# Half-height PE transposes for attention probabilities and rotary q/k, with the turn, retention and PV steps rescheduled and some moved to other PSUM banks

A Trainium2 kernel in raw Bass, reviewed for correctness before it was run.

## The reference

~~~python
import math
import jax, jax.numpy as jnp
from jax import lax
import numpy as np
D_MODEL = 1024
BATCH = 1
SEQ = 256
DEPTH = 1
RET_HEADS = 4
RET_QK_DIM = 64
RET_V_DIM = 128
RET_CHUNK = 128
RET_WIDTH = RET_HEADS * RET_V_DIM
MOBA_HEADS = 8
MOBA_HEAD_DIM = 64
MOBA_WIDTH = MOBA_HEADS * MOBA_HEAD_DIM
MOBA_BLOCK = 256
MOBA_TOPK = 3
MOBA_QBLOCK = 64
REL_BUCKETS = 32
REL_MAX_DIST = 128
D_FF = -(-8 * D_MODEL // (3 * 256)) * 256
MIX_WIDTH = RET_WIDTH + MOBA_WIDTH
IN_COLS = 2 * RET_HEADS * RET_QK_DIM + 2 * RET_WIDTH + 3 * MOBA_WIDTH
EPS = 1e-6
ROPE_BASE = 10000.0
kernel_name = "hybrid_retention_moba_sandwich_block"
def rmsnorm(x, g):
    xf = x.astype(jnp.float32)
    y = xf * lax.rsqrt(jnp.mean(xf * xf, axis=-1, keepdims=True) + EPS)
    return (y * g.astype(jnp.float32)).astype(x.dtype)
def head_rmsnorm(x):
    xf = x.astype(jnp.float32)
    return (xf * lax.rsqrt(jnp.mean(xf * xf, axis=-1, keepdims=True) + EPS)).astype(x.dtype)
def rotary(x):
    s, d = x.shape[1], x.shape[-1]
    half = d // 2
    inv_freq = ROPE_BASE ** (-jnp.arange(half, dtype=jnp.float32) / half)
    ang = jnp.arange(s, dtype=jnp.float32)[:, None] * inv_freq[None, :]
    cos = jnp.cos(ang)[None, :, None, :]
    sin = jnp.sin(ang)[None, :, None, :]
    xf = x.astype(jnp.float32)
    x1, x2 = xf[..., :half], xf[..., half:]
    return jnp.concatenate([x1 * cos - x2 * sin, x2 * cos + x1 * sin], axis=-1).astype(x.dtype)
def t5_bucket(rel):
    n = jnp.maximum(rel, 0)
    max_exact = REL_BUCKETS // 2
    is_small = n < max_exact
    nf = jnp.maximum(n, 1).astype(jnp.float32)
    large = max_exact + (jnp.log(nf / max_exact) / math.log(REL_MAX_DIST / max_exact)
                         * (REL_BUCKETS - max_exact)).astype(jnp.int32)
    large = jnp.minimum(large, REL_BUCKETS - 1)
    return jnp.where(is_small, n, large)
def retention(q, k, v):
    b, s, h, dk = q.shape
    dv = v.shape[-1]
    c = RET_CHUNK
    n = s // c
    def to_chunks(t):
        return t.astype(jnp.float32).reshape(b, n, c, h, t.shape[-1]).transpose(1, 0, 3, 2, 4)
    qc, kc, vc = to_chunks(q), to_chunks(k), to_chunks(v)
    log_gamma = jnp.log1p(-jnp.exp(jnp.linspace(math.log(1.0 / 32), math.log(1.0 / 512), RET_HEADS)))
    log_gamma = log_gamma.astype(jnp.float32)
    idx = jnp.arange(c, dtype=jnp.float32)
    diff = idx[:, None] - idx[None, :]
    intra_decay = jnp.where(diff >= 0, jnp.exp(jnp.maximum(diff, 0.0)[None] * log_gamma[:, None, None]), 0.0)
    q_decay = jnp.exp((idx + 1.0)[None, :] * log_gamma[:, None])
    k_decay = jnp.exp((c - 1.0 - idx)[None, :] * log_gamma[:, None])
    chunk_decay = jnp.exp(c * log_gamma)
    def step(state, inp):
        qi, ki, vi = inp
        scores = jnp.einsum('bhid,bhjd->bhij', qi, ki) * intra_decay[None]
        o = jnp.einsum('bhij,bhje->bhie', scores, vi)
        o = o + jnp.einsum('bhid,bhde->bhie', qi * q_decay[None, :, :, None], state)
        new_state = state * chunk_decay[None, :, None, None] + jnp.einsum(
            'bhjd,bhje->bhde', ki * k_decay[None, :, :, None], vi)
        return new_state, o
    state0 = jnp.zeros((b, h, dk, dv), jnp.float32)
    _, o = lax.scan(step, state0, (qc, kc, vc))
    return o.transpose(1, 0, 3, 2, 4).reshape(b, s, h, dv).astype(v.dtype)
def moba_attention(q, k, v, rel_bias):
    b, s, h, d = q.shape
    bs = MOBA_BLOCK
    nb = -(-s // bs)
    sp = nb * bs
    pad = sp - s
    def prep(t):
        return jnp.pad(t, ((0, 0), (0, pad), (0, 0), (0, 0))).transpose(0, 2, 1, 3)
    q, k, v = prep(q), prep(k), prep(v)
    kb = k.reshape(b, h, nb, bs, d)
    vb = v.reshape(b, h, nb, bs, d)
    k_mean = jnp.mean(kb.astype(jnp.float32), axis=3)
    gate = jnp.einsum('bhsd,bhnd->bhsn', q.astype(jnp.float32), k_mean)
    q_blk = jnp.arange(sp) // bs
    fully_past = jnp.arange(nb)[None, :] < q_blk[:, None]
    gate = jnp.where(fully_past[None, None], gate, -jnp.inf)
    topk = min(MOBA_TOPK, nb)
    vals, sel = lax.top_k(gate, topk)
    valid = jnp.isfinite(vals)
    sel = jnp.where(valid, sel, 0)
    bias_t = rel_bias.T.astype(jnp.float32)
    scale = d ** -0.5
    bi = jnp.arange(b)[:, None, None, None]
    hi = jnp.arange(h)[None, :, None, None]
    kidx = jnp.arange(bs)
    def query_block(start):
        qs = lax.dynamic_slice_in_dim(q, start, MOBA_QBLOCK, axis=2)
        sel_b = lax.dynamic_slice_in_dim(sel, start, MOBA_QBLOCK, axis=2)
        valid_b = lax.dynamic_slice_in_dim(valid, start, MOBA_QBLOCK, axis=2)
        qp = start + jnp.arange(MOBA_QBLOCK)
        k_sel = kb[bi, hi, sel_b]
        v_sel = vb[bi, hi, sel_b]
        s_sel = jnp.einsum('bhqd,bhqnkd->bhqnk', qs, k_sel).astype(jnp.float32) * scale
        kp_sel = sel_b[..., None] * bs + kidx
        bias_sel = bias_t[hi[..., None], t5_bucket(qp[None, None, :, None, None] - kp_sel)]
        s_sel = jnp.where(valid_b[..., None], s_sel + bias_sel, -jnp.inf)
        own = start // bs
        k_own = lax.dynamic_index_in_dim(kb, own, axis=2, keepdims=False)
        v_own = lax.dynamic_index_in_dim(vb, own, axis=2, keepdims=False)
        s_own = jnp.einsum('bhqd,bhkd->bhqk', qs, k_own).astype(jnp.float32) * scale
        rel_own = qp[:, None] - (own * bs + kidx)[None, :]
        bias_own = bias_t[:, t5_bucket(rel_own)]
        s_own = jnp.where(rel_own[None, None] >= 0, s_own + bias_own[None], -jnp.inf)
        logits = jnp.concatenate([s_sel.reshape(b, h, MOBA_QBLOCK, topk * bs), s_own], axis=-1)
        p = jax.nn.softmax(logits, axis=-1).astype(v.dtype)
        p_sel = p[..., :topk * bs].reshape(b, h, MOBA_QBLOCK, topk, bs)
        p_own = p[..., topk * bs:]
        return (jnp.einsum('bhqnk,bhqnkd->bhqd', p_sel, v_sel)
                + jnp.einsum('bhqk,bhkd->bhqd', p_own, v_own))
    starts = jnp.arange(sp // MOBA_QBLOCK) * MOBA_QBLOCK
    o = lax.map(query_block, starts)
    o = o.transpose(1, 2, 0, 3, 4).reshape(b, h, sp, d)[:, :, :s]
    return o.transpose(0, 2, 1, 3)
def setup_inputs(seed: int = 0) -> dict:
    key = jax.random.key(seed)
    ks = jax.random.split(key, 12)
    f32 = jnp.float32
    def w(k, shape, fan_in):
        return jax.random.normal(k, shape, f32) * fan_in ** -0.5
    def gain(k):
        return 1.0 + 0.02 * jax.random.normal(k, (DEPTH, D_MODEL), f32)
    return {
        "x": jax.random.normal(ks[0], (BATCH, SEQ, D_MODEL), f32),
        "w_in": w(ks[1], (DEPTH, D_MODEL, IN_COLS), D_MODEL),
        "w_out": w(ks[2], (DEPTH, MIX_WIDTH, D_MODEL), MIX_WIDTH),
        "pre_mix_norm": gain(ks[3]),
        "post_mix_norm": gain(ks[4]),
        "pre_ffn_norm": gain(ks[5]),
        "post_ffn_norm": gain(ks[6]),
        "rel_bias": 0.5 * jax.random.normal(ks[7], (REL_BUCKETS, MOBA_HEADS), f32),
        "w_gate": w(ks[8], (DEPTH, D_MODEL, D_FF), D_MODEL),
        "w_up": w(ks[9], (DEPTH, D_MODEL, D_FF), D_MODEL),
        "w_down": w(ks[10], (DEPTH, D_FF, D_MODEL), D_FF),
    }
def reference(x, w_in, w_out, pre_mix_norm, post_mix_norm, pre_ffn_norm, post_ffn_norm,
              rel_bias, w_gate, w_up, w_down):
    b, s, _ = x.shape
    sizes = [RET_HEADS * RET_QK_DIM, RET_HEADS * RET_QK_DIM, RET_WIDTH, RET_WIDTH,
             MOBA_WIDTH, MOBA_WIDTH, MOBA_WIDTH]
    split_at = np.cumsum(sizes)[:-1].tolist()
    for layer in range(DEPTH):
        h = rmsnorm(x, pre_mix_norm[layer])
        proj = h @ w_in[layer]
        rq, rk, rv, rg, mq, mk, mv = jnp.split(proj, split_at, axis=-1)
        rq = rotary(rq.reshape(b, s, RET_HEADS, RET_QK_DIM))
        rk = rotary(rk.reshape(b, s, RET_HEADS, RET_QK_DIM)) * (RET_QK_DIM ** -0.5)
        rv = rv.reshape(b, s, RET_HEADS, RET_V_DIM)
        ret = head_rmsnorm(retention(rq, rk, rv)).reshape(b, s, RET_WIDTH)
        ret = jax.nn.silu(rg) * ret
        moba = moba_attention(mq.reshape(b, s, MOBA_HEADS, MOBA_HEAD_DIM),
                              mk.reshape(b, s, MOBA_HEADS, MOBA_HEAD_DIM),
                              mv.reshape(b, s, MOBA_HEADS, MOBA_HEAD_DIM),
                              rel_bias).reshape(b, s, MOBA_WIDTH)
        mix = jnp.concatenate([ret, moba], axis=-1) @ w_out[layer]
        x = x + rmsnorm(mix, post_mix_norm[layer])
        h = rmsnorm(x, pre_ffn_norm[layer])
        f = (jax.nn.silu(h @ w_gate[layer]) * (h @ w_up[layer])) @ w_down[layer]
        x = x + rmsnorm(f, post_ffn_norm[layer])
    return x
_drawn_inputs = setup_inputs
def setup_inputs(seed=0):
    import zlib
    import numpy as np
    out = dict(_drawn_inputs(seed))
    spreads = {}
    factors = {'post_mix_norm': 3.484, 'pre_ffn_norm': 3.235, 'post_ffn_norm': 4.753}
    for name, (base, spread) in spreads.items():
        noise = np.random.default_rng([zlib.crc32(name.encode()), seed]).standard_normal(out[name].shape)
        drawn = base * np.exp(spread * noise) if base else spread * noise
        out[name] = __import__('jax').numpy.asarray(drawn.astype(out[name].dtype))
    for name, factor in factors.items():
        out[name] = (out[name] * factor).astype(out[name].dtype)
    return out
~~~

## The kernel before

This version passed the check below.

Parts that the change does not touch are left out, as marked.

~~~python
import math
from contextlib import ExitStack
import numpy as np
import concourse.bass as bass
from concourse import mybir
F32 = mybir.dt.float32
F32R = mybir.dt.float32r
BF16 = mybir.dt.bfloat16
ALU = mybir.AluOpType
ACT = mybir.ActivationFunctionType
AX_X = mybir.AxisListType.X
P = 128
D = 1024
S = 256
NT = S // P
NK = D // P
RH, RD, RV = 4, 64, 128
MH, MD = 8, 64
MB = MH * MD // P
IN_COLS = 2 * RH * RD + 2 * RH * RV + 3 * MH * MD
DFF = -(-8 * D // (3 * 256)) * 256
EPS = 1e-6
BUCKETS, MAX_DIST = 32, 128
CW = 512
UNIT = 1024
RQK_COL, RV_COL, RG_COL, MQ_COL, MK_COL, MV_COL = range(6)
ORDER = [MQ_COL, MK_COL, MV_COL, RQK_COL, RV_COL, RG_COL]
NG = IN_COLS // CW
UPG = NK * CW // UNIT
KPU = UNIT // CW
N_IN = NG * UPG
WOUT_K = [4, 5, 6, 7, 0, 1, 2, 3]
N_OUT = len(WOUT_K)
FG = 256
NF = DFF // FG
GU = NK * 2 * FG // UNIT
DN = FG * D // (P * UNIT)
PER = GU + DN
RAW = 6
RING = 8
DRING = 4
HALVED = 4
WARM = 10
LEAD = 4
LO_UNITS = {15: [], 16: [], 17: [], 18: [19, 20, 21], 19: [22, 23]}
MASKED = 1e30
REV = 2 * P + S // 2
Q_T, K_T, S0, RQK_T = 6, 9, 10, 18
RS_U = 20
RPV_SLOT = {21: [0, 1], 22: [2, 3]}
FOURS = [10, 14]
EVAC = [15, 19]
EVAC_LO = [19, 20]
XG_U = 22
def backwards(ap):
    *outer, (step, n) = [list(d) for d in ap.ap]
    return bass.AP(ap.tensor, ap.offset + (n - 1) * step, [*outer, [-step, n]])
def hybrid_layer(nc, xt, x, g_post_mix, g_pre_ffn, g_post_ffn, rel_bias,
                 w_in, w_out, w_gu, w_dn, ident_c, rope_c, decay_c, bucket_c, bias_row, out):
    with ExitStack() as ctx:
        def sb(name, shape, dt=F32, scope=ctx):
            return scope.enter_context(nc.sbuf_tensor(name, shape, dt))
        def sem(name):
            return ctx.enter_context(nc.semaphore(name))
        raw = sb("raw", [P, RAW, UNIT])
# ... lines 66 to 68 left out
        a_lo = sb("a_lo", [P, NK, S], F32R)
        m_hi = sb("m_hi", [P, NK, S], F32R)
        m_lo = sb("m_lo", [P, NK, S], F32R)
        xs = sb("xs", [P, NT, D])
        xg = sb("xg", [P, NT, D])
# ... lines 74 to 77 left out
        v = xg[:, 0, :].rearrange("p (t c) -> p t c", c=CW)
        ident = sb("ident", [P, P])
        ms = sb("ms", [P, 4, NT, 2])
        va = sb("va", [P, 4, NT])
# ... lines 82 to 86 left out
        RET_ = 4
        FACTORS = [(what, t) for what in (X_, RET_, MIX_, X1_, F_) for t in range(NT)]
# ... lines 89 to 127 left out
        bank01 = ctx.enter_context(nc.psum_tensor("bank01", [P, 2, CW], F32))
        bank23 = ctx.enter_context(nc.psum_tensor("bank23", [P, 2, CW], F32))
        bank45 = ctx.enter_context(nc.psum_tensor("bank45", [P, 2, CW], F32))
        bank67 = ctx.enter_context(nc.psum_tensor("bank67", [P, 2, CW], F32))
# ... lines 132 to 224 left out
        res_ready = sem("res_ready")
        out_stored = sem("out_stored")
        def gu_n(g, s):
            return N_IN + N_OUT + GU + PER * (g - 1) + s
        def dn_n(g, j):
            if isinstance(g, int) and g == NF - 1:
                return N_IN + N_OUT + GU + PER * g + j
            return N_IN + N_OUT + GU + PER * g + GU + j
        assert PER == RAW
        def score_bank(h):
            n, j = divmod(h, 4)
            return (pj[1 - n] if j < 2 else wk)[:, j % 2, :]
        def turn_bank(h):
            return [wk[:, 0, :], wk[:, 1, :], po[:, 1, :], wk[:, 0, :]][h % 4]
        def po_heads(j):
            return po[:, j, :].rearrange("p (n i) -> p n i", i=P)
        def turned_heads(m, j):
            return m[:, 4 + 2 * j:6 + 2 * j, :].rearrange("p b (t i) -> p (b t) i", i=P)
        def gain(k):
            return xT[:, k:k + 1]
        def x_block(k):
            return xT[:, NK + k * S:NK + (k + 1) * S]
        def wait_x_block(eng, k):
            if k == 0:
                eng.wait_ge(xt_first, 16)
            elif k == 1 or k % KPU == 0:
                eng.wait_ge(xt_loaded[k // KPU], 16)
        def wait_raw(eng, n, rounds=0):
            eng.wait_ge(raw_loaded[n % RAW], 16 * rounds + 16 * (n // RAW + 1))
        def wait_factor(eng, what, t):
            eng.wait_ge(rstd_ready, FACTORS.index((what, t)) + 1)
        def wait_projection(eng, group, t):
            if t == 0:
# ... lines 258 to 277 left out
        def _(sp):
            def load(n, slot, src):
                if not (isinstance(n, int) and n < RAW):
                    sp.wait_ge(lo_ready, n - RAW + 1)
                sp.dma_start(raw[:, slot, :], src).then_inc(raw_loaded[slot], 16)
            def load_x(k0, k1, done):
                a, b = (NK + k0 * S if k0 else 0), NK + k1 * S
                sp.dma_start(xT[:, a:b], xt[:, a:b]).then_inc(done, 16)
            for n in range(N_IN):
                if 5 <= n < 5 + NT:
                    sp.dma_start(xs[:, n - 5, :], x[(n - 5) * P:(n - 4) * P, :]).then_inc(x_loaded[n - 5], 16)
                if n == 6:
                    sp.dma_start(ident[:, :], ident_c).then_inc(ident_loaded, 16)
                if n < HALVED:
                    for i in range(KPU):
# ... lines 293 to 305 left out
                if n == 15:
                    sp.dma_start(decay[:, :, :], decay_c).then_inc(decay_loaded, 16)
                if n == 16:
                    sp.dma_start(gp[:, :], g_pre_ffn.broadcast_to([P, D])).then_inc(gp_loaded, 16)
# ... lines 310 to 337 left out
        def _(pool):
            def factor(i):
# ... lines 340 to 342 left out
                pool.wait_ge(var_ready, i + 1)
                pool.tensor_tensor(dst, src, half[:, 0:src.shape[1]], ALU.pow).then_inc(rstd_ready, 1)
            pool.memset(rel[BUCKETS:BUCKETS + 1, :], 1.0).then_inc(rel_one, 1)
            pool.wait_ge(rel_one, 1)
            pool.memset(half[:, :], -0.5).then_inc(half_ready, 1)
            pool.wait_ge(half_ready, 1)
            pool.wait_ge(brow_ready, 1)
# ... lines 350 to 369 left out
        def _(act):
            def hi_in(n):
                wait_raw(act, n)
                if n >= RING:
                    act.wait_ge(w_used, n - RING + 1)
                act.activation(w_hi[:, n % RING, :], raw[:, n % RAW, :], ACT.Copy).then_inc(hi_ready, 1)
            squared = [0]
            def squares(what, t, c, src):
                if squared[0]:
                    act.wait_ge(sq_done, squared[0])
# ... lines 380 to 384 left out
            act.wait_ge(half_ready, 1)
            act.activation(warm[:, :], half[:, :], ACT.Copy).then_inc(warmed, 1)
            for i in range(NK // KPU):
                for k in range(KPU * i, KPU * (i + 1)):
# ... lines 389 to 396 left out
                    wait_x_block(act, k)
                    act.activation(a_hi[:, k, :], x_block(k), ACT.Copy, scale=gain(k)).then_inc(x_hi, 1)
            def rows_out(dst, group, scale, done):
                for t in range(NT):
                    wait_projection(act, group, t)
                    act.activation(dst[:, t, :], pj[group % 2][:, t, :], ACT.Copy,
                                   scale=scale(t)).then_inc(done, 1)
            def turned_out(dst, src, turned, done, order=lambda ap: ap):
                for t in range(NT):
                    act.wait_ge(turned, t + 1)
                    act.activation(dst[:, :, t * P:(t + 1) * P],
                                   order(src[:, t, :].rearrange("p (b i) -> p b i", i=P)), ACT.Copy
                                   ).then_inc(done, 1)
            def r_x(t):
                return rstd[:, X_, t:t + 1]
            for u in range(N_IN):
                if u in EVAC:
                    j = EVAC.index(u)
                    act.wait_ge(pv_done, 4 * j + 4)
                    act.activation(turned_heads(m_hi, j), backwards(po_heads(j)), ACT.Copy
                                   ).then_inc(ahead_hi, 1)
                for h in range(u - 1 - S0, u + 3 - S0) if u - 1 in FOURS else ():
                    act.wait_ge(l_ready, h + 1)
                    for t, (a, b) in enumerate([(0, P), (P, 3 * P)]):
                        act.activation(pr[:, h % 4, a:b], pr[:, h % 4, a:b], ACT.Exp,
                                       bias=lmin[:, t, h:h + 1], scale=-1.0,
                                       accum_out=esum[:, t, h:h + 1]).then_inc(p_ready, 1)
                if u == Q_T + 1:
                    turned_out(qT, wk, q_turned, qT_ready, order=backwards)
                if u == K_T + 1:
                    act.wait_ge(k_turned, 1)
                    act.activation(kT[:, :, 0:P], wk[:, 0, :].rearrange("p (b i) -> p b i", i=P), ACT.Copy
                                   ).then_inc(kT_ready, 1)
                for i in range(2):
                    for h in (u - 3 - i - S0 + 2 * i, u - 2 - i - S0 + 2 * i) if u - 3 - i in FOURS else ():
                        act.wait_ge(pt_done, h + 1)
                        if h >= 4:
                            act.wait_ge(pv_done, h - 3)
                        act.activation(pT[:, h % 4, :], turn_bank(h)[:, 0:3 * P], ACT.Copy).then_inc(pT_ready, 1)
                if u == UPG:
                    act.wait_ge(nq_ready, 1)
                    wait_factor(act, X_, NT - 1)
                    rows_out(qn, 0, lambda t: nq[:, t:t + 1], q_nat)
                if u == 2 * UPG:
                    rows_out(kn, 1, r_x, k_nat)
                if u == 3 * UPG:
                    rows_out(v, 2, r_x, v_nat)
                hi_in(u + LEAD)
                if u == 0:
                    act.wait_ge(brow_done, 1)
                    act.activation(brow[:, :], wk[0:MH, 0, 0:REV], ACT.Copy).then_inc(brow_ready, 1)
                if u < NT:
                    act.wait_ge(w_used, 1)
                    act.wait_ge(x_loaded[u], 16)
                    for c in range(2):
                        squares(X_, u, c, xs[:, u, c * CW:(c + 1) * CW])
                if u == RQK_T + 1:
                    for t in range(NT):
                        act.wait_ge(r_turned, t + 1)
                        src = bank23[:, t, :].rearrange("p (b i) -> p b i", i=P)
                        toks = slice(t * P, (t + 1) * P)
                        act.activation(rqk[:, 0:RH, toks], src, ACT.Copy).then_inc(rT_ready, 1)
                if u == 5 * UPG:
                    rows_out(rv, 4, r_x, rv_nat)
                if u == XG_U + 1:
                    act.wait_ge(ro_done, RH)
                    for t in range(NT):
                        act.activation(ret[:, t, :], ro[:, t, :], ACT.Square, scale=1.0 / math.sqrt(RV)
                                       ).then_inc(sq4_done, 1)
            for t in range(NT):
                wait_projection(act, NG - 1, t)
                act.activation(gate[:, t, :], pj[1][:, t, :], ACT.Silu, scale=r_x(t)).then_inc(gate_ready, 1)
            for n in range(N_IN + LEAD, N_IN + N_OUT):
                hi_in(n)
            for t, b in ((0, 1), (1, 0)):
                act.wait_ge(mix_turned, t + 1)
                act.activation(m_hi[:, 0:4, t * P:(t + 1) * P],
                               wk[:, b, :].rearrange("p (b i) -> p b i", i=P), ACT.Copy
                               ).then_inc(mhi_ready, 1)
            for s in range(GU):
# ... lines 477 to 480 left out
            def a_hi_part(t, c):
                act.wait_ge(hg_turned, 2 * t + c + 1)
                act.activation(a_hi[:, 4 * c:4 * c + 4, t * P:(t + 1) * P],
                               ph[:, c, :].rearrange("p (b i) -> p b i", i=P), ACT.Copy
                               ).then_inc(ahi_ready, 1)
            def x1_squares(t):
# ... lines 487 to 495 left out
            def hi_gu(g, s, g0):
# ... lines 497 to 499 left out
                act.wait_ge(w_used, N_IN + N_OUT + GU * g + s - RING + 1)
                act.activation(w_hi[:, a0 % RING, :], raw[:, n0 % RAW, :], ACT.Copy).then_inc(hi_ready, 1)
            def hi_dn(g, j, g0):
                n0 = dn_n(g0, j)
# ... lines 504 to 514 left out
            def h_hi_part(g, t):
# ... lines 516 to 518 left out
                act.activation(h_hi[:, t, :, :], pt(g)[:, t, 0:FG].rearrange("p (b i) -> p b i", i=P),
                               ACT.Copy).then_inc(hhi_ready[t], 1)
            def group(g, g0, more=True):
                if g0 > 1:
                    h_hi_part(g - 1, 1)
# ... lines 524 to 563 left out
        def _(dve):
            steps = [0]
            def small(ins):
                steps[0] += 1
                ins.then_inc(stat, 1)
                dve.wait_ge(stat, steps[0])
            def lo_in(n):
                dve.wait_ge(hi_ready, n + 1)
                dve.tensor_tensor(w_lo[:, n % RING, :], raw[:, n % RAW, :],
                                  w_hi[:, n % RING, :].bitcast(F32), ALU.subtract).then_inc(lo_ready, 1)
            def factor(what, t, squared):
                dve.wait_ge(sq_done, squared)
                dve.tensor_scalar(va[:, what, t:t + 1], ms[:, what, t, 0:1], ms[:, what, t, 1:2], EPS,
                                  ALU.add, ALU.add).then_inc(var_ready, 1)
            for i in range(NK // KPU):
                for k in range(KPU * i, KPU * (i + 1)):
                    if i < HALVED:
                        cols = slice(k % KPU * CW, (k % KPU + 1) * CW)
                        dve.wait_ge(hi_half if k % KPU == 0 else hi_ready, i + 1)
                        dve.tensor_tensor(w_lo[:, i, cols], raw[:, i, cols], w_hi[:, i, cols].bitcast(F32),
                                          ALU.subtract).then_inc(lo_half if k % KPU == 0 else lo_ready, 1)
                    wait_x_block(dve, k)
                    dve.wait_ge(x_hi, k + 1)
                    dve.scalar_tensor_tensor(out=a_lo[:, k, :], in0=x_block(k), scalar=gain(k),
                                             in1=a_hi[:, k, :].bitcast(F32), op0=ALU.mult,
                                             op1=ALU.subtract).then_inc(x_lo, 1)
            def rotary(t):
                half = RD // 2
                r = rstd[:, X_, t:t + 1]
                src = pj[1][:, t, :].rearrange("p (n d) -> p n d", d=half)
                halves = pj[1][:, t, :].rearrange("p (n a d) -> p n a d", a=2, d=half)
                turned = rot_b[:, :].rearrange("p (n a d) -> p n a d", a=2, d=half)
                def table(i, n):
                    return rope[:, t, i:i + 1, :].broadcast_to([P, n, half])
                wait_projection(dve, 3, t)
                dve.scalar_tensor_tensor(out=rot[:, t, :].rearrange("p (n d) -> p n d", d=half), in0=src,
                                         scalar=r, in1=table(0, 4 * RH), op0=ALU.mult, op1=ALU.mult)
                dve.scalar_tensor_tensor(out=turned[:, :, 0, :], in0=halves[:, :, 1, :], scalar=r,
                                         in1=table(2, 2 * RH), op0=ALU.mult, op1=ALU.mult)
                small(dve.scalar_tensor_tensor(out=turned[:, :, 1, :], in0=halves[:, :, 0, :], scalar=r,
                                               in1=table(1, 2 * RH), op0=ALU.mult, op1=ALU.mult))
                dve.tensor_tensor(rot[:, t, :], rot[:, t, :], rot_b[:, :], ALU.add).then_inc(rot_ready, 1)
                dve.wait_ge(rot_ready, t + 1)
            def logits(h):
                dve.wait_ge(s_done, h + 1)
                if h >= 4:
                    dve.wait_ge(pt_done, h - 3)
                for t, (a, b) in enumerate([(0, P), (P, 3 * P)]):
                    ins = dve.tensor_tensor_reduce(out=pr[:, h % 4, a:b], in0=score_bank(h)[:, a:b],
                                                   in1=bias[:, h, P - t * P:S], scale=1.0,
                                                   scalar=3.0e38, op0=ALU.add, op1=ALU.min,
                                                   accum_out=lmin[:, t, h:h + 1])
                ins.then_inc(l_ready, 1)
            for u in range(N_IN):
                if u == K_T:
                    dve.wait_ge(k_turned, NT)
                    dve.tensor_copy(kT[:, :, P:S], wk[:, 1, :].rearrange("p (b i) -> p b i", i=P)
                                    ).then_inc(kT_odd, 1)
                if u - 1 in FOURS:
                    if u == S0 + 1:
                        dve.wait_ge(bias_loaded, 16)
                    for h in range(u - 1 - S0, u + 3 - S0):
                        logits(h)
                scaled_heads = ((u - 1 - S0, u - S0) if u - 1 in FOURS else
                                (u - S0, u + 1 - S0) if u - 2 in FOURS else ())
                for h in scaled_heads:
                    dve.wait_ge(p_ready, NT * (h + 1))
                    small(dve.reciprocal(erec[:, :, h:h + 1], esum[:, :, h:h + 1]))
                    for t, (a, b) in enumerate([(0, P), (P, 3 * P)]):
                        dve.tensor_scalar(pr[:, h % 4, a:b], pr[:, h % 4, a:b], erec[:, t, h:h + 1], None,
                                          ALU.mult).then_inc(pn_ready, 1)
                if u == 4 * UPG:
                    dve.wait_ge(rope_loaded, 16)
                    rotary(0)
                if u == 4 * UPG + 1:
                    rotary(1)
                if u <= RS_U:
                    for n in LO_UNITS.get(u, [u + LEAD]):
                        lo_in(n)
                if u < NT:
                    factor(X_, u, 2 * u + 2)
                if u == NT:
                    wait_factor(dve, X_, NT - 1)
                    dve.tensor_scalar(nq[:, :], rstd[:, X_, :], -1.0 / math.sqrt(MD), None, ALU.mult
                                      ).then_inc(nq_ready, 1)
                for h in range(RH) if u == RS_U + 1 else ():
                    if h == 0:
                        dve.wait_ge(decay_loaded, 16)
                    dve.wait_ge(rs_done, h + 1)
                    dve.tensor_tensor(rs[:, h, :], [wk, po][h // 2][:, h % 2, 0:3 * P], decay[:, h, :],
                                      ALU.mult).then_inc(rs_ready, 1)
                if u > RS_U:
                    lo_in(u + LEAD)
                if u in EVAC_LO:
                    j = EVAC_LO.index(u)
                    dve.wait_ge(ahead_hi, j + 1)
                    dve.tensor_tensor(turned_heads(m_lo, j), backwards(po_heads(j)),
                                      turned_heads(m_hi, j).bitcast(F32), ALU.subtract
                                      ).then_inc(ahead_lo, 1)
                if u == XG_U:
                    dve.wait_ge(gp_loaded, 16)
                    dve.wait_ge(pv_done, MH)
                    for t in range(NT):
                        dve.wait_ge(x_loaded[t], 16)
                        dve.tensor_tensor(xg[:, t, :], xs[:, t, :], gp[:, :], ALU.mult
                                          ).then_inc(xg_ready, 1)
                if u == XG_U + 1:
                    for t in range(NT):
                        dve.wait_ge(sq4_done, t + 1)
                        small(dve.tensor_reduce(rms4[:, t, :],
                                                ret[:, t, :].rearrange("p (h e) -> p h e", e=RV),
# ... lines 675 to 677 left out
                    for t in range(NT):
                        wait_factor(dve, RET_, t)
                        dve.tensor_tensor(ret[:, t, :].rearrange("p (h e) -> p h e", e=RV),
                                          ro[:, t, :].rearrange("p (h e) -> p h e", e=RV),
                                          rs4[:, t, :].unsqueeze(2).broadcast_to([P, RH, RV]),
                                          ALU.mult).then_inc(ret_ready, 1)
            for t in range(NT):
# ... lines 685 to 738 left out
            def lo_gu(g, s, g0):
# ... lines 740 to 742 left out
                dve.tensor_tensor(w_lo[:, slot, :], raw[:, n0 % RAW, :], w_hi[:, slot, :].bitcast(F32),
                                  ALU.subtract).then_inc(lo_ready, 1)
            def lo_dn(g, j, g0):
                n0 = dn_n(g0, j)
                slot = (DN * g0 + j) % DRING
                dve.wait_ge(hi_ready, dn_n(g, j) + 1)
                dve.tensor_tensor(d_lo[:, slot, :], raw[:, n0 % RAW, :], d_hi[:, slot, :].bitcast(F32),
                                  ALU.subtract).then_inc(lo_ready, 1)
            def hidden(g, t):
                dve.wait_ge(sil_ready[t], g + 1)
# ... lines 753 to 757 left out
            def h_lo_part(g, t):
                dve.wait_ge(hhi_ready[t], g + 1)
                dve.tensor_tensor(h_lo[:, t, :, :], pt(g)[:, t, 0:FG].rearrange("p (b i) -> p b i", i=P),
                                  h_hi[:, t, :, :].bitcast(F32), ALU.subtract).then_inc(hlo_ready[t], 1)
            def group(g, g0, more=True):
                if g0 > 1:
                    h_lo_part(g - 1, 1)
# ... lines 765 to 804 left out
            for t in range(NT):
                for c in range(2):
                    cols = slice(c * CW, (c + 1) * CW)
                    if c == 0:
                        dve.wait_ge(sq_done, 13 + 2 * t)
# ... lines 810 to 815 left out
                for c in range(2):
                    cols = slice(c * CW, (c + 1) * CW)
                    dve.scalar_tensor_tensor(out=res[:, t, cols], in0=res[:, t, cols],
                                             scalar=rstd[:, F_, t:t + 1], in1=xs[:, t, cols],
                                             op0=ALU.mult, op1=ALU.add).then_inc(res_ready, 1)
        @block.tensor
        def _(pe):
            def product(acc, hi, lo, wh, wl, first, last):
                pe.matmul(acc, hi, wh, start=first, stop=False)
                pe.matmul(acc, hi, wl, start=False, stop=False)
                return pe.matmul(acc, lo, wh, start=False, stop=last)
            def tile(t):
                return slice(t * P, (t + 1) * P)
            def turn(dst, src, blocks, done):
                for b in range(blocks):
                    ins = pe.transpose(dst[:, b * P:(b + 1) * P], src[:, b * P:(b + 1) * P], ident[:, :])
                ins.then_inc(done, 1)
            ones = nc.const_aps.tensor(1.0, (P, CW), BF16)
            for _ in range(WARM):
                pe.matmul(bank67[:, 0, :], ones[:, 0:P], ones, start=True, stop=True)
            def bias_row_product():
                pe.wait_ge(rel_one, 1)
                pe.wait_ge(rel_loaded, 32)
                pe.matmul(wk[0:MH, 0, 0:REV], rel[:, :], bucket[:, :], start=True, stop=True
                          ).then_inc(brow_done, 1)
            def first_unit(u):
                for i in range(KPU):
                    k, cols = KPU * u + i, slice(i * CW, (i + 1) * CW)
                    pe.wait_ge(hi_half if i == 0 else hi_ready, u + 1)
                    pe.wait_ge(x_hi, k + 1)
                    for t in range(NT):
                        pe.matmul(pj[0][:, t, :], a_hi[:, k, tile(t)], w_hi[:, u, cols],
                                  start=(k == 0), stop=False)
                    pe.wait_ge(lo_half if i == 0 else lo_ready, u + 1)
                    for t in range(NT):
                        pe.matmul(pj[0][:, t, :], a_hi[:, k, tile(t)], w_lo[:, u, cols],
                                  start=False, stop=False)
                    pe.wait_ge(x_lo, k + 1)
                    for t in range(NT):
                        ins = pe.matmul(pj[0][:, t, :], a_lo[:, k, tile(t)], w_hi[:, u, cols],
                                        start=False, stop=(k == NK - 1))
                        if t == 0 and k == NK - 1:
                            ins.then_inc(proj_done, 1)
                    if k == 0:
                        bias_row_product()
                ins.then_inc(w_used, 1)
            for u in range(N_IN):
                g, s = divmod(u, UPG)
                if u < HALVED:
                    first_unit(u)
                else:
                    pe.wait_ge(lo_ready, u + 1)
                for t in range(0 if u < HALVED else NT):
                    if s == 0:
                        if g == 2:
                            pe.wait_ge(q_nat, t + 1)
                        if g == 3:
                            pe.wait_ge(l_ready, 2)
                        if g == 4:
                            pe.wait_ge(l_ready, 6)
                        if g == 5:
                            pe.wait_ge(rT_ready, t + 1)
                    for i in range(KPU):
                        k = KPU * s + i
                        if g == 0 and t == 0:
                            pe.wait_ge(x_lo, k + 1)
                        ins = product(pj[g % 2][:, t, :], a_hi[:, k, tile(t)], a_lo[:, k, tile(t)],
                                      w_hi[:, u % RING, i * CW:(i + 1) * CW],
                                      w_lo[:, u % RING, i * CW:(i + 1) * CW],
                                      first=(k == 0), last=(k == NK - 1))
                    if s == UPG - 1 and t == 0:
                        ins.then_inc(proj_done, 1)
                if u >= HALVED:
                    ins.then_inc(w_used, 1)
                if u == Q_T:
                    pe.wait_ge(ident_loaded, 16)
                    pe.wait_ge(brow_ready, 1)
                    for t in range(NT):
                        pe.wait_ge(q_nat, t + 1)
                        turn(wk[:, t, :], qn[:, t, :], MB, q_turned)
                if u == K_T:
                    for t in range(NT):
                        pe.wait_ge(k_nat, t + 1)
                        pe.wait_ge(qT_ready, t + 1)
                        turn(wk[:, t, :], kn[:, t, :], MB, k_turned)
                if u in FOURS:
                    n = FOURS.index(u)
                    pe.wait_ge(kT_ready, 1)
                    pe.wait_ge(kT_odd, 1)
                    if n == 1:
                        pe.wait_ge(pT_ready, 4)
                    for b in (2 * n, 2 * n + 1):
                        for t, keys in enumerate([slice(0, P), slice(0, S)]):
                            cols = slice(t * P, (2 * t + 1) * P)
                            for odd in range(2):
                                rows = slice(64 * odd, 64 * odd + 64)
                                ins = pe.matmul(score_bank(2 * b + odd)[:, cols], qT[rows, b, tile(t)],
                                                kT[rows, b, keys], start=True, stop=True)
                                if t == 1:
                                    ins.then_inc(s_done, 1)
                for i in range(2):
                    for h in (u - 2 - i - S0 + 2 * i, u - 1 - i - S0 + 2 * i) if u - 2 - i in FOURS else ():
                        if i == 0:
                            pe.wait_ge(l_ready, h // 4 * 4 + 4)
                        elif h % 4 == 3:
                            pe.wait_ge(pT_ready, h - 2)
                        pe.wait_ge(pn_ready, NT * (h + 1))
                        turn(turn_bank(h), pr[:, h % 4, :], 3, pt_done)
                if u - 4 in FOURS:
                    n = FOURS.index(u - 4)
                    if n == 0:
                        pe.wait_ge(v_nat, NT)
                    pe.wait_ge(pT_ready, 4 * n + 4)
                    for b in (2 * n, 2 * n + 1):
                        for t in range(NT):
                            for odd in range(2):
                                rows = slice(64 * odd, 64 * odd + 64)
                                h = 2 * b + odd
                                ins = pe.matmul(po[rows, n, b % 2 * S + t * P:(b % 2 + 1) * S],
                                                v[:, t, h * MD:(h + 1) * MD], pT[:, h % 4, 2 * t * P:(t + 2) * P],
                                                start=(t == 0), stop=(t == 1))
                                if t == 1:
                                    ins.then_inc(pv_done, 1)
                if u == RQK_T:
                    for t in range(NT):
                        pe.wait_ge(rot_ready, t + 1)
                        turn(bank23[:, t, :], rot[:, t, :], 4, r_turned)
                if u == RS_U:
                    pe.wait_ge(rT_ready, NT)
                    pe.wait_ge(pT_ready, MH)
                    for b in range(RH // 2):
                        if b == 1:
                            pe.wait_ge(ahead_lo, 2)
                        for t, toks in enumerate([slice(0, S), slice(P, S)]):
                            for odd in range(2):
                                rows = slice(64 * odd, 64 * odd + 64)
                                ins = pe.matmul([wk, po][b][:, odd, 2 * t * P:(2 + t) * P],
                                                rqk[rows, RH // 2 + b, tile(t)], rqk[rows, b, toks],
                                                start=True, stop=True)
                                if t == 1:
                                    ins.then_inc(rs_done, 1)
                for h in RPV_SLOT.get(u, []):
                    cols = slice(h * RV, (h + 1) * RV)
                    if h == 0:
                        pe.wait_ge(rv_nat, NT)
                    pe.wait_ge(rs_ready, h + 1)
                    pe.matmul(ro[:, 0, cols], rs[:, h, 0:P], rv[:, 0, cols], start=True, stop=True)
                    pe.matmul(ro[:, 1, cols], rs[:, h, P:2 * P], rv[:, 0, cols], start=True, stop=False)
                    pe.matmul(ro[:, 1, cols], rs[:, h, 2 * P:3 * P], rv[:, 1, cols],
                              start=False, stop=True).then_inc(ro_done, 1)
            def mixer(t, part, c, between=None):
                for i in range(4 * part, 4 * part + 4):
                    k, n = WOUT_K[i], N_IN + i
                    if t == 0:
                        pe.wait_ge(lo_ready, n + 1)
                    ins = product(pm[t][:, c, :], m_hi[:, k, tile(t)], m_lo[:, k, tile(t)],
                                  w_hi[:, n % RING, c * CW:(c + 1) * CW],
                                  w_lo[:, n % RING, c * CW:(c + 1) * CW],
                                  first=(i == 0), last=(i == N_OUT - 1))
                    if t == 1 and c == 1:
                        ins.then_inc(w_used, 1)
                    if between and i == 4 * part + 1:
                        between()
                return ins
            for t, b in ((0, 1), (1, 0)):
                if t == 0:
                    pe.wait_ge(ahead_lo, 2)
                else:
                    pe.wait_ge(gate_ready, NT)
                for c in range(2):
                    mixer(t, 0, c)
                pe.wait_ge(mix_ready, t + 1)
                turn(wk[:, b, :], mix[:, t, 0:CW], 4, mix_turned)
            pe.wait_ge(mlo_ready, 1)
            for c in range(2):
# ... lines 991 to 1000 left out
            def gate_up(g, t, g0, hook=None):
                if not (isinstance(g, int) and g <= 1):
                    pe.wait_ge(hid_ready[t], g)
                for s in range(GU):
# ... lines 1005 to 1015 left out
                    if t == 1:
                        ins.then_inc(w_used, 1)
                    elif s == GU - 1:
                        ins.then_inc(gu_done, 1)
                    if hook:
                        hook(s)
# ... lines 1022 to 1026 left out
            def down(g, t, g0, last=False):
# ... lines 1028 to 1030 left out
                for c in range(2):
                    for j in range(DN):
# ... lines 1033 to 1039 left out
                        if t == 1 and c == 1 and not last:
                            ins.then_inc(d_used, 1)
                    if last:
                        ins.then_inc(f_done, 1)
                if t == 0 and not last:
                    ins.then_inc(dn_done, 1)
            def first_hidden(s):
                if s == 1:
# ... lines 1048 to 1111 left out
def kernel(**inputs):
# ... lines 1113 to 1116 left out
    args = {k: nc.dram_tensor(f"in_{k}", v.shape, mybir.dt.from_np(v.dtype), kind="ExternalInput").ap()
            for k, v in arrays.items()}
    args["bias_row"] = nc.dram_tensor("bias_row", (MH, REV), F32, kind="Internal").ap()
    args["out"] = nc.dram_tensor("out", (S, D), F32, kind="ExternalOutput").ap()
# ... lines 1121 to 1124 left out
~~~

## The change

The change splits each 128-row transpose into two 64-row transposes that sit on different row tiles of the PE array and write to different PSUM banks, so the two halves can run side by side. Four heads of probabilities are turned in one slot (`FOURS_T`) into both banks of `wk` and `po`, and ScalarE reassembles them with one strided copy per head. The rotary q/k turn uses the same scheme in `bank23`. The PV and evacuation steps of heads 4–7 and the retention scores move to later units, `ahead_low(0)` moves to an earlier one, retention scores take their banks through `retention_bank`, and the low-part schedule is rebalanced to match.

~~~diff
--- before.py
+++ after.py
@@ -41,17 +41,19 @@
 DRING = 4
 HALVED = 4
 WARM = 10
 LEAD = 4
-LO_UNITS = {15: [], 16: [], 17: [], 18: [19, 20, 21], 19: [22, 23]}
+LO_UNITS = {15: [], 16: [19], 17: [], 18: [20, 21], 19: [22, 23]}
 MASKED = 1e30
 REV = 2 * P + S // 2
-Q_T, K_T, S0, RQK_T = 6, 9, 10, 18
-RS_U = 20
-RPV_SLOT = {21: [0, 1], 22: [2, 3]}
+Q_T, K_T, S0, RQK_T = 6, 9, 10, 19
+RS_U = 21
+RPV_SLOT = {22: [0, 1, 2, 3]}
 FOURS = [10, 14]
-EVAC = [15, 19]
-EVAC_LO = [19, 20]
+FOURS_T = [13, 19]
+FOURS_PV = [14, 21]
+EVAC = [15, 22]
+EVAC_LO = [17, 22]
 XG_U = 22
 def backwards(ap):
     *outer, (step, n) = [list(d) for d in ap.ap]
     return bass.AP(ap.tensor, ap.offset + (n - 1) * step, [*outer, [-step, n]])
@@ -233,10 +235,14 @@
         assert PER == RAW
         def score_bank(h):
             n, j = divmod(h, 4)
             return (pj[1 - n] if j < 2 else wk)[:, j % 2, :]
-        def turn_bank(h):
-            return [wk[:, 0, :], wk[:, 1, :], po[:, 1, :], wk[:, 0, :]][h % 4]
+        H = P // 2
+        def turned_halves(h):
+            banks = wk if h % 4 < 2 else po
+            return banks[:, :, h % 2 * 3 * H:(h % 2 + 1) * 3 * H].rearrange("p f (n i) -> p n f i", i=H)
+        def retention_bank(h):
+            return [wk[:, 0, :], wk[:, 1, :], po[:, 0, :], ro[:, 0, :]][h]
         def po_heads(j):
             return po[:, j, :].rearrange("p (n i) -> p n i", i=P)
         def turned_heads(m, j):
             return m[:, 4 + 2 * j:6 + 2 * j, :].rearrange("p b (t i) -> p (b t) i", i=P)
@@ -426,14 +432,16 @@
                 if u == K_T + 1:
                     act.wait_ge(k_turned, 1)
                     act.activation(kT[:, :, 0:P], wk[:, 0, :].rearrange("p (b i) -> p b i", i=P), ACT.Copy
                                    ).then_inc(kT_ready, 1)
-                for i in range(2):
-                    for h in (u - 3 - i - S0 + 2 * i, u - 2 - i - S0 + 2 * i) if u - 3 - i in FOURS else ():
+                if u - 1 in FOURS_T:
+                    n = FOURS_T.index(u - 1)
+                    for h in range(4 * n, 4 * n + 4):
                         act.wait_ge(pt_done, h + 1)
-                        if h >= 4:
-                            act.wait_ge(pv_done, h - 3)
-                        act.activation(pT[:, h % 4, :], turn_bank(h)[:, 0:3 * P], ACT.Copy).then_inc(pT_ready, 1)
+                        if n == 1:
+                            act.wait_ge(pv_done, 4)
+                        act.activation(pT[:, h % 4, :].rearrange("p (n f i) -> p n f i", f=2, i=H),
+                                       turned_halves(h), ACT.Copy).then_inc(pT_ready, 1)
                 if u == UPG:
                     act.wait_ge(nq_ready, 1)
                     wait_factor(act, X_, NT - 1)
                     rows_out(qn, 0, lambda t: nq[:, t:t + 1], q_nat)
@@ -450,13 +458,13 @@
                     act.wait_ge(x_loaded[u], 16)
                     for c in range(2):
                         squares(X_, u, c, xs[:, u, c * CW:(c + 1) * CW])
                 if u == RQK_T + 1:
-                    for t in range(NT):
-                        act.wait_ge(r_turned, t + 1)
-                        src = bank23[:, t, :].rearrange("p (b i) -> p b i", i=P)
-                        toks = slice(t * P, (t + 1) * P)
-                        act.activation(rqk[:, 0:RH, toks], src, ACT.Copy).then_inc(rT_ready, 1)
+                    act.wait_ge(r_turned, 1)
+                    for f in range(2):
+                        act.activation(rqk[:, 0:RH, :].rearrange("p b (t f i) -> p t b f i", f=2, i=H)[:, :, :, f, :],
+                                       bank23[:, f, :].rearrange("p (t b i) -> p t b i", b=RH, i=H), ACT.Copy
+                                       ).then_inc(rT_ready, 1)
                 if u == 5 * UPG:
                     rows_out(rv, 4, r_x, rv_nat)
                 if u == XG_U + 1:
                     act.wait_ge(ro_done, RH)
@@ -603,8 +611,13 @@
                 small(dve.scalar_tensor_tensor(out=turned[:, :, 1, :], in0=halves[:, :, 0, :], scalar=r,
                                                in1=table(1, 2 * RH), op0=ALU.mult, op1=ALU.mult))
                 dve.tensor_tensor(rot[:, t, :], rot[:, t, :], rot_b[:, :], ALU.add).then_inc(rot_ready, 1)
                 dve.wait_ge(rot_ready, t + 1)
+            def ahead_low(j):
+                dve.wait_ge(ahead_hi, j + 1)
+                dve.tensor_tensor(turned_heads(m_lo, j), backwards(po_heads(j)),
+                                  turned_heads(m_hi, j).bitcast(F32), ALU.subtract
+                                  ).then_inc(ahead_lo, 1)
             def logits(h):
                 dve.wait_ge(s_done, h + 1)
                 if h >= 4:
                     dve.wait_ge(pt_done, h - 3)
@@ -636,8 +649,10 @@
                     dve.wait_ge(rope_loaded, 16)
                     rotary(0)
                 if u == 4 * UPG + 1:
                     rotary(1)
+                if u == EVAC_LO[0]:
+                    ahead_low(0)
                 if u <= RS_U:
                     for n in LO_UNITS.get(u, [u + LEAD]):
                         lo_in(n)
                 if u < NT:
@@ -649,18 +664,14 @@
                 for h in range(RH) if u == RS_U + 1 else ():
                     if h == 0:
                         dve.wait_ge(decay_loaded, 16)
                     dve.wait_ge(rs_done, h + 1)
-                    dve.tensor_tensor(rs[:, h, :], [wk, po][h // 2][:, h % 2, 0:3 * P], decay[:, h, :],
+                    dve.tensor_tensor(rs[:, h, :], retention_bank(h)[:, 0:3 * P], decay[:, h, :],
                                       ALU.mult).then_inc(rs_ready, 1)
                 if u > RS_U:
                     lo_in(u + LEAD)
-                if u in EVAC_LO:
-                    j = EVAC_LO.index(u)
-                    dve.wait_ge(ahead_hi, j + 1)
-                    dve.tensor_tensor(turned_heads(m_lo, j), backwards(po_heads(j)),
-                                      turned_heads(m_hi, j).bitcast(F32), ALU.subtract
-                                      ).then_inc(ahead_lo, 1)
+                if u == EVAC_LO[1]:
+                    ahead_low(1)
                 if u == XG_U:
                     dve.wait_ge(gp_loaded, 16)
                     dve.wait_ge(pv_done, MH)
                     for t in range(NT):
@@ -829,8 +840,13 @@
             def turn(dst, src, blocks, done):
                 for b in range(blocks):
                     ins = pe.transpose(dst[:, b * P:(b + 1) * P], src[:, b * P:(b + 1) * P], ident[:, :])
                 ins.then_inc(done, 1)
+            def turn_halves(dst, src):
+                for half in range(2):
+                    rows = slice(half * H, (half + 1) * H)
+                    ins = pe.transpose(dst[:, half, :], src[rows, :], ident[rows, rows])
+                return ins
             ones = nc.const_aps.tensor(1.0, (P, CW), BF16)
             for _ in range(WARM):
                 pe.matmul(bank67[:, 0, :], ones[:, 0:P], ones, start=True, stop=True)
             def bias_row_product():
@@ -873,9 +889,9 @@
                             pe.wait_ge(l_ready, 2)
                         if g == 4:
                             pe.wait_ge(l_ready, 6)
                         if g == 5:
-                            pe.wait_ge(rT_ready, t + 1)
+                            pe.wait_ge(rT_ready, NT)
                     for i in range(KPU):
                         k = KPU * s + i
                         if g == 0 and t == 0:
                             pe.wait_ge(x_lo, k + 1)
@@ -912,18 +928,41 @@
                                 ins = pe.matmul(score_bank(2 * b + odd)[:, cols], qT[rows, b, tile(t)],
                                                 kT[rows, b, keys], start=True, stop=True)
                                 if t == 1:
                                     ins.then_inc(s_done, 1)
-                for i in range(2):
-                    for h in (u - 2 - i - S0 + 2 * i, u - 1 - i - S0 + 2 * i) if u - 2 - i in FOURS else ():
-                        if i == 0:
-                            pe.wait_ge(l_ready, h // 4 * 4 + 4)
-                        elif h % 4 == 3:
-                            pe.wait_ge(pT_ready, h - 2)
+                if u in FOURS_T:
+                    n = FOURS_T.index(u)
+                    pe.wait_ge(l_ready, 4 * n + 4)
+                    if n == 1:
+                        pe.wait_ge(ahead_lo, 1)
+                    for h in range(4 * n, 4 * n + 4):
                         pe.wait_ge(pn_ready, NT * (h + 1))
-                        turn(turn_bank(h), pr[:, h % 4, :], 3, pt_done)
-                if u - 4 in FOURS:
-                    n = FOURS.index(u - 4)
+                        for i in range(3):
+                            ins = turn_halves(turned_halves(h)[:, i, :, :], pr[:, h % 4, i * P:(i + 1) * P])
+                        ins.then_inc(pt_done, 1)
+                if u == RQK_T:
+                    for t in range(NT):
+                        pe.wait_ge(rot_ready, t + 1)
+                        for b in range(RH):
+                            ins = turn_halves(bank23[:, :, (t * RH + b) * H:(t * RH + b + 1) * H],
+                                              rot[:, t, b * P:(b + 1) * P])
+                    ins.then_inc(r_turned, 1)
+                if u == RS_U:
+                    pe.wait_ge(rT_ready, NT)
+                    pe.wait_ge(pT_ready, MH)
+                    pe.wait_ge(ahead_lo, 1)
+                    pe.wait_ge(rv_nat, NT)
+                    for b in range(RH // 2):
+                        for t, toks in enumerate([slice(0, S), slice(P, S)]):
+                            for odd in range(2):
+                                rows = slice(64 * odd, 64 * odd + 64)
+                                ins = pe.matmul(retention_bank(2 * b + odd)[:, 2 * t * P:(2 + t) * P],
+                                                rqk[rows, RH // 2 + b, tile(t)], rqk[rows, b, toks],
+                                                start=True, stop=True)
+                                if t == 1:
+                                    ins.then_inc(rs_done, 1)
+                if u in FOURS_PV:
+                    n = FOURS_PV.index(u)
                     if n == 0:
                         pe.wait_ge(v_nat, NT)
                     pe.wait_ge(pT_ready, 4 * n + 4)
                     for b in (2 * n, 2 * n + 1):
@@ -935,31 +974,11 @@
                                                 v[:, t, h * MD:(h + 1) * MD], pT[:, h % 4, 2 * t * P:(t + 2) * P],
                                                 start=(t == 0), stop=(t == 1))
                                 if t == 1:
                                     ins.then_inc(pv_done, 1)
-                if u == RQK_T:
-                    for t in range(NT):
-                        pe.wait_ge(rot_ready, t + 1)
-                        turn(bank23[:, t, :], rot[:, t, :], 4, r_turned)
-                if u == RS_U:
-                    pe.wait_ge(rT_ready, NT)
-                    pe.wait_ge(pT_ready, MH)
-                    for b in range(RH // 2):
-                        if b == 1:
-                            pe.wait_ge(ahead_lo, 2)
-                        for t, toks in enumerate([slice(0, S), slice(P, S)]):
-                            for odd in range(2):
-                                rows = slice(64 * odd, 64 * odd + 64)
-                                ins = pe.matmul([wk, po][b][:, odd, 2 * t * P:(2 + t) * P],
-                                                rqk[rows, RH // 2 + b, tile(t)], rqk[rows, b, toks],
-                                                start=True, stop=True)
-                                if t == 1:
-                                    ins.then_inc(rs_done, 1)
                 for h in RPV_SLOT.get(u, []):
                     cols = slice(h * RV, (h + 1) * RV)
-                    if h == 0:
-                        pe.wait_ge(rv_nat, NT)
-                    pe.wait_ge(rs_ready, h + 1)
+                    pe.wait_ge(rs_ready, RH)
                     pe.matmul(ro[:, 0, cols], rs[:, h, 0:P], rv[:, 0, cols], start=True, stop=True)
                     pe.matmul(ro[:, 1, cols], rs[:, h, P:2 * P], rv[:, 0, cols], start=True, stop=False)
                     pe.matmul(ro[:, 1, cols], rs[:, h, 2 * P:3 * P], rv[:, 1, cols],
                               start=False, stop=True).then_inc(ro_done, 1)
~~~

## The check

The check is the build for the chip, then a run in the instruction-level simulator with its race detector on. The run must end, and the outputs must be finite and agree with the reference within bounds. The ways it can end:

A. it passes
B. a data race: two accesses to the same memory (SBUF, PSUM or DRAM) that nothing orders, a PSUM bank conflict among them
C. a semaphore race: a wait that different increments can meet, or an increment or clear that is not ordered with a wait and can change what the wait sees
D. deadlock or hang: instructions wait on each other for ever, whether the build finds the cycle, the simulator stops, or the run times out
E. NaN or inf turns up in an output or on the way
F. wrong values: finite, but they differ from the reference by more than the check allows
G. a read of memory that was never written or still holds another tile's data, or an access out of bounds
H. the build refuses the kernel: no space, an operand or instruction that the hardware rules do not allow, or a check of the builder such as low-precision accumulation
I. the chip stops the program with an error

## The review, before the run

**Layout.** `turned_halves(h)` gives `[p, n, f, i]`, with bank `f`, column `h%2*192 + n*64 + i`. `turn_halves` writes `pr[f*64+i, n*128+p]` there. The copy into `pT` viewed as `(n f i)` restores the old order. `rqk` from `bank23[p, f, (t*4+b)*64+i]` is also right. `ident[rows, rows]` is a 64×64 identity on the partitions of `src[rows, :]`. All access patterns have at most three free dims. Half 0 always writes bank 0 and half 1 bank 1, so two row tiles never meet in a bank.

**Unit schedule.** `lo_in` covers 4..18 at u=0..14, 19 at 16, 20–21 at 18, 22–23 at 19, and 24..27 at 20..23. Each unit appears once and before PE needs it. `hi_in(u+4)` needs `w_used` u-3 and a load gated by `lo_ready` u-1; both come earlier. No cycle found: PE 19 waits on DVE 17, ACT 20 on PE 19, PE 21 on ACT 20, DVE 22 on PE 21, PE 22 on DVE 22.

**Rotary turn.** For t=0 it writes both banks of `bank23` after only `rot_ready` 1, while `rotary(1)` reads bank 1. This is closed: PE has already passed `pe.wait_ge(ahead_lo, 1)` at u=19. `ahead_low(0)` follows `rotary(1)` in DVE order, and `rotary(1)` ends in a wait for `rot_ready` 2.

**Retention.** The banks are wk0, wk1, po0 and ro0. `pT_ready` 8, `ahead_lo` 1 and `rv_nat` 2 free them. `pe.wait_ge(rs_ready, RH)` protects ro0 before the retention PV. PV for heads 4–7 uses po1, apart from the DVE read of po0.

**Other reuse.**
- `pr` slots: `pt_done` h-3.
- `pT` slots: `pv_done` 4.
- `xg` over `v`: `pv_done` 8.
- Group 5 on `bank23`: `rT_ready` 2, incremented once per bank.
- Mixer: `ahead_lo` 2.
- Not visible: whether `rs` or `rv` shares SBUF with `pT`. PV of heads 4–7 now follows the retention scores, so such sharing would matter.

**Least trust: the probability turn against its evacuation.** Previously every head had its own bank through `turn_bank`, and the one reuse (h%4==3 on wk0) waited for `pT_ready`. Now heads 0 and 1 both occupy both banks of `wk`, columns 0:192 and 192:384. Heads 2 and 3 do the same in `po`.

PE at u=13 increments `pt_done` after each head and goes straight on: `pe.wait_ge(pn_ready, NT * (h + 1))` was satisfied by DVE at u=11 and 12. ACT at u=14 does `act.wait_ge(pt_done, h + 1)` and reads `turned_halves(h)`. With `pt_done` = 1 it reads wk banks 0 and 1 on all partitions while PE writes six transposes of head 1 into the same two banks.

Nothing orders that read with those writes. Earlier ACT waits do not help: `hi_in(17)` only needs `w_used` 10, so ACT is likely already parked at the `pt_done` wait. The same holds for heads 2/3 in `po`, and again at u=19/20 for heads 4/5 and 6/7.

The addresses are disjoint, but the Trainium skill's PSUM page says two engines on one bank and 32-partition quadrant collide even at disjoint columns, and that semaphores must guard PSUM by bank. The rest of the kernel keeps that discipline: the rotary copy waits for its whole turn, `po_heads` waits for all four heads, and the final stage has DVE wait on `sq_done` 13+2t. A wait for `pt_done` covering the pair of heads that shares the banks is missing.

**Numerics.** The transposes only move data; no other arithmetic changes.

Chances: A 24%, B 64%, C 2%, D 3%, E 1%, F 2%, G 1%, H 3%, I 0%.

Forecast: B

## The result

The version failed with a data race.

~~~text
PsumBankConflict: PSUM bank conflict (core 0): Activation READ(bank45) and the earlier PE WRITE(bank45) both use PSUM bank 4, partitions 0-31, and nothing orders them: the earlier instruction is PE instruction #214 and engine Activation is only synchronized with PE instructions through #209. Two engines may not access one 2048-byte PSUM bank within the same 32-partition quadrant at the same time, reads included and whether or not their bytes overlap (here partitions 0-127 on PE and 0-127 on Activation): the bank is one single-ported RAM per partition and the hardware does not arbitrate. On trn2 the NEFF runs to completion and NRT reports TRAINIUM_NC_ERROR_TYPE_PSUM_COLLISION (NRT_EXEC_COMPLETED_WITH_ERR, code 1004), a colliding read can return corrupted data and a colliding Activation or DVE write is mostly dropped; measured for every pairing of a PE write, an Activation read or write and a DVE read or write in one block, clean across quadrants and across banks. Order the two with a semaphore wait, or put them on different banks. (neuron-cc's scheduler fences such pairs, in a pass concourse does not run; Tile serializes the accesses to each PSUM bank.)
Prior Instruction I-1524 :  PE Matmult out=[dt.float32@bank45_set+320:[[1024, 128], [1, 64]]] in=[dt.float32@ident_set:[[128, 64], [1, 64]], dt.float32@pr_set+640:[[1536, 64], [1, 128]]] start_tensor_calc=True stop_tensor_calc=True is_transpose=True tile_size=(64, 128) tile_position=(0, 0) 
Current Instruction I-462 : ACT Activation wait:S[pt_done]>=1 out=[dt.float32@pT_set:[[1536, 128], [1, 384]]] in=[dt.float32@bank45_set:[[1024, 128], [64, 3], [512, 2], [1, 64]], 0, 1, 0] func=ActivationFunctionType.Copy  update:S[pT_ready]++1
~~~

## The repair

A later version passed the same check. Against the failing version:

~~~diff
--- before.py
+++ after.py
@@ -430,19 +430,19 @@
                 if u == Q_T + 1:
                     turned_out(qT, wk, q_turned, qT_ready, order=backwards)
                 if u == K_T + 1:
                     act.wait_ge(k_turned, 1)
                     act.activation(kT[:, :, 0:P], wk[:, 0, :].rearrange("p (b i) -> p b i", i=P), ACT.Copy
                                    ).then_inc(kT_ready, 1)
                 if u - 1 in FOURS_T:
                     n = FOURS_T.index(u - 1)
                     for h in range(4 * n, 4 * n + 4):
-                        act.wait_ge(pt_done, h + 1)
+                        act.wait_ge(pt_done, h // 2 * 2 + 2)
                         if n == 1:
                             act.wait_ge(pv_done, 4)
                         act.activation(pT[:, h % 4, :].rearrange("p (n f i) -> p n f i", f=2, i=H),
                                        turned_halves(h), ACT.Copy).then_inc(pT_ready, 1)
                 if u == UPG:
                     act.wait_ge(nq_ready, 1)
                     wait_factor(act, X_, NT - 1)
                     rows_out(qn, 0, lambda t: nq[:, t:t + 1], q_nat)
                 if u == 2 * UPG:
~~~

## Why

**The fault.** Before the change each turned head lay in one bank. The new layout spreads every head over two banks:

`banks = wk if h % 4 < 2 else po`
`return banks[:, :, h % 2 * 3 * H:(h % 2 + 1) * 3 * H]`

Heads 0 and 1 both use both banks of `wk`, at columns 0–191 and 192–383. Heads 2 and 3 share `po` in the same way. The semaphore protocol stayed per head. PE ends each head with `ins.then_inc(pt_done, 1)`, and ScalarE waits with `act.wait_ge(pt_done, h + 1)`.

**How the message comes about.** The Activation carries `wait:S[pt_done]>=1`, so h = 0. `FOURS_T` starts at 13, which places this copy in ScalarE's trip u=14. Its input `bank45_set:[[1024, 128], [64, 3], [512, 2], [1, 64]]` is `turned_halves(0)`, so `bank45` is `wk`.

The PE instruction writes `bank45_set+320`. 320 = 192 + 2·64 + 0, which is head 1, block 2, in the first of the two banks. Its source `pr_set+640` agrees: 640 = 384 + 256, again head 1, block 2. A start at partition 0 and 64 rows make it half 0.

That is the fifth of head 1's six transposes. If ScalarE is ordered through head 0's last transpose, #209, head 1 occupies #210 to #215 and the fifth is #214. These are the two numbers in the message.

After head 0, PE waits only for `pe.wait_ge(pn_ready, NT * (h + 1))`, which VectorE raises without any regard to ScalarE's copy. The columns are disjoint, but the bank and the partitions are the same, and the detector judges by bank and 32-partition quadrant.

**The repair.** It changes one line: `act.wait_ge(pt_done, h // 2 * 2 + 2)`. The waits become 2, 2, 4, 4 for heads 0–3 and 6, 6, 8, 8 for heads 4–7. ScalarE starts on a pair of banks only when both heads in it have been turned. PE may meanwhile turn the next pair, but in the other two banks.

PE's return to the banks was already ordered. The second set of turns waits for `pe.wait_ge(ahead_lo, 1)`, which follows ScalarE's u=14 copies through `ahead_hi`. The scores at u=14 wait for `pe.wait_ge(pT_ready, 4)`.

This is a cure, because it adds the missing order between the two engines. It cannot deadlock: PE's path to the second head of a pair needs no `pT` copy of the first.

The other lines of the change (`LO_UNITS`, `retention_bank`, the `bank23` turn, the moved PV and evacuation) played no part in this fault. The later version's only shown difference is the one line, and it passed.

**Not settled.** The tool reports only one conflict. The same gap for heads 2/3 in `po`, and for heads 4–7 on the second trip, follows from the same lines but no run shows it. Why the detector names the fifth transpose and not the first is not shown either.

## On a chip

It could do harm: the Trainium skill's page "PSUM — Partial Sum Buffer" states that a TensorE write and a ScalarE read on one bank and quadrant collide even at disjoint columns, that the run then ends with status 1004, and that the colliding read mostly gets wrong data, which here would be the attention probabilities in `pT`. Nothing shown measures whether these two instructions would overlap in time on a given run; the code only shows that nothing prevents it.

## The review in hindsight

The review forecast B and named the conflict that the tool reported: ScalarE's copy of head 0 after `pt_done` = 1 against PE's transposes of head 1 in the same banks of `wk`. The deciding step was to compare the granularity of the signal, one head, with that of the new layout, two heads per pair of banks: "Now heads 0 and 1 both occupy both banks of `wk`". It then did not stop at disjoint columns but applied the bank and quadrant rule. The remedy it asked for, a wait covering the pair, is what the repair does.

One step was thin. It said "The same holds ... again at u=19/20" without listing ScalarE's waits before that block. The code bears it out: in ScalarE's trip u=20 the copies of heads 4–7 stand before the `r_turned` wait and before `rows_out(rv, 4, r_x, rv_nat)`, so neither could have ordered them. The remark that ScalarE was probably already parked at the wait concerns timing, which an ordering check does not need.

## What to carry to other kernels

When a change packs several items into a PSUM bank that used to hold one, recount every wait on that bank: each producer write into the bank must be ordered before the consumer's read or after it, and a signal that the consumer's own item is ready does not give that. Disjoint columns are no defence, because PSUM must be guarded by bank and 32-partition quadrant. Splitting one write across two banks, so that PE row tiles can run together, doubles the banks each item occupies and can give its reader new neighbours to collide with.
